# A change to a kernel

A Trainium2 kernel in Tile. Each change is traced through the code before it is run; then its result is given, and at the end why.

## The inputs

From the reference program:

~~~python
D_MODEL = 1024
BATCH = 1
SEQ = 256
DEPTH = 1
MIX_DIM = D_MODEL
HEAD_DIM = 64
ATTN_DIM = MIX_DIM // 2
N_ATTN_HEADS = ATTN_DIM // HEAD_DIM
POOL_DIM = MIX_DIM - ATTN_DIM
POOL_WINDOWS = (2, 4, 8, 16)
N_POOL_GROUPS = len(POOL_WINDOWS)
POOL_GROUP_DIM = POOL_DIM // N_POOL_GROUPS
Q_BLOCK = 128
IN_DIM = POOL_DIM + 3 * ATTN_DIM + N_ATTN_HEADS
N_EXPERT_GROUPS = 4
EXPERTS_PER_GROUP = 8
TOP_K = 2
D_EXPERT = D_MODEL // 2
PLE_DIM = 256
EPS = 1e-6
kernel_name = "hybrid_pool_fox_hmoe_ple"
_drawn_inputs = setup_inputs
def setup_inputs(seed: int = 0) -> dict:
    key = jax.random.key(seed)
    ks = jax.random.split(key, 24)
    L, D, H = DEPTH, D_MODEL, N_ATTN_HEADS
    G, E, F = N_EXPERT_GROUPS, EXPERTS_PER_GROUP, D_EXPERT
    nrm = lambda k, shape, fan_in: jax.random.normal(k, shape, jnp.float32) * (fan_in ** -0.5)
    gain = lambda k, shape: 1.0 + 0.02 * jax.random.normal(k, shape, jnp.float32)
    return {
        "x": jax.random.normal(ks[0], (BATCH, SEQ, D), jnp.float32),
        "p": jax.random.normal(ks[1], (L, BATCH, SEQ, PLE_DIM), jnp.float32),
        "g_mix": gain(ks[2], (L, D)),
        "w_in": nrm(ks[3], (L, D, IN_DIM), D),
        "b_f": jnp.linspace(1.0, 4.0, H, dtype=jnp.float32)[None, :] + 0.1 * jax.random.normal(ks[4], (L, H), jnp.float32),
        "w_pool": nrm(ks[5], (L, N_POOL_GROUPS, POOL_GROUP_DIM, POOL_GROUP_DIM), POOL_GROUP_DIM),
        "s_pool": gain(ks[6], (L, POOL_DIM)),
        "w_out": nrm(ks[7], (L, MIX_DIM, D), MIX_DIM),
        "g_ffn": gain(ks[8], (L, D)),
        "w_grp": nrm(ks[9], (L, D, G), D),
        "b_grp": 0.01 * jax.random.normal(ks[10], (L, G), jnp.float32),
        "w_rt": nrm(ks[11], (L, D, G * E), D),
        "b_rt": 0.01 * jax.random.normal(ks[12], (L, G * E), jnp.float32),
        "w_e_gate": nrm(ks[13], (L, G, E, D, F), D),
        "w_e_up": nrm(ks[14], (L, G, E, D, F), D),
        "w_e_down": nrm(ks[15], (L, G, E, F, D), F),
        "g_ple": gain(ks[16], (L, D)),
        "w_ple_gate": nrm(ks[17], (L, D, D), D),
        "w_ple_proj": nrm(ks[18], (L, PLE_DIM, D), PLE_DIM),
        "g_final": gain(ks[19], (D,)),
    }
def setup_inputs(seed=0):
    import zlib
    import numpy as np
    out = dict(_drawn_inputs(seed))
    spreads = {}
    factors = {'s_pool': 2.706,
     'b_grp': 8.0,
     'b_rt': 17.559,
     'g_ple': 64.0,
     'g_final': 8.009,
     'g_ffn': 3.869}
    for name, (base, spread) in spreads.items():
        noise = np.random.default_rng([zlib.crc32(name.encode()), seed]).standard_normal(out[name].shape)
        drawn = base * np.exp(spread * noise) if base else spread * noise
        out[name] = __import__('jax').numpy.asarray(drawn.astype(out[name].dtype))
    for name, factor in factors.items():
        out[name] = (out[name] * factor).astype(out[name].dtype)
    return out
~~~

## The kernel

This version passes the check below. Parts that the changes do not touch are left out, as marked.

~~~python
from contextlib import ExitStack
import concourse.bass as bass
import concourse.tile as tile
from concourse import mybir
from concourse.masks import make_identity
from concourse._compat import with_exitstack
F32 = mybir.dt.float32
F32R = mybir.dt.float32r
BF = mybir.dt.bfloat16
I32 = mybir.dt.int32
U32 = mybir.dt.uint32
AF = mybir.ActivationFunctionType
ALU = mybir.AluOpType
AX = mybir.AxisListType
PSUM = bass.MemoryType.PSUM
# ... lines 16 to 21 stand in the diff
    nc = tc.nc
    T, D = 256, 1024
    HD = 64
    NE, CAP, GCAP = 32, 32, 128
    NP, NQ = NE // 2, NE // 4
    const = ctx.enter_context(tc.tile_pool(name="const", bufs=1))
    big = ctx.enter_context(tc.tile_pool(name="big", bufs=1))
    wk = ctx.enter_context(tc.tile_pool(name="wk", bufs=1))
    st = ctx.enter_context(tc.tile_pool(name="st", bufs=1))
    psA = ctx.enter_context(tc.tile_pool(name="psA", bufs=2, space=PSUM))
    psB = ctx.enter_context(tc.tile_pool(name="psB", bufs=4, space=PSUM))
    def acc(name):
        return psA.tile([128, 512], F32, tag="acc", name=name)
    def tb_(name):
        return psA.tile([128, 512], F32, tag="t", name=name)
    def bankB(name):
        return psB.tile([128, 512], F32, tag="b", name=name)
    def region(i, name, dt=F32):
        return big.tile([128, 2048], dt, tag=f"R{i}", name=name)
    def halves(ids, name, rows):
        ts = [big.tile([128, 1024], F32, tag=f"R{i}", name=f"{name}{z}")
              .rearrange("p (k c) -> p k c", k=rows // 2) for z, i in enumerate(ids)]
        return ts, lambda r: ts[r // (rows // 2)][:, r % (rows // 2), :]
    def quarter(i, name, dt=F32):
        return big.tile([128, 1024], dt, tag=f"Q{i}", name=name)
    X = big.tile([128, 2, D], F32, tag="X", name="X")
    x_v = x[0].rearrange("(b p) d -> p b d", p=128)
    win_v = w_in[0].rearrange("(p k) c -> p k c", k=8)
    def by_cols(i, name, c0):
        ws = []
        for ch in range(2):
            w = region(i + ch, f"{name}{ch}").rearrange("p (k c) -> p k c", k=8)
# ... lines 54 to 61 left out
    nc.sync.dma_start(X[:, 0, :], x_v[:, 0, :])
    nc.sync.dma_start(X[:, 1, :], x_v[:, 1, :])
    for k2 in range(4):
        load_v(k2)
    wf = quarter(3, "wf")[:, 0:64].rearrange("p (k c) -> p k c", k=8)
    nc.sync.dma_start(wf, win_v[:, :, 2048:2056])
    sprow = quarter(1, "sprow")[0:4, 0:128]
    nc.sync.dma_start(sprow, s_pool[0].rearrange("(g p) -> g p", p=128))
    w_u = by_cols(10, "w_u", 0)
    rows = const.tile([1, 44], F32, name="rows")
    nc.sync.dma_start(rows[:, 0:8], b_f)
    nc.sync.dma_start(rows[:, 8:12], b_grp)
    nc.sync.dma_start(rows[:, 12:44], b_rt)
    w_q = by_cols(12, "w_q", 512)
    BD = region(7, "BD")
# ... lines 77 to 90 left out
    w_o = []
    for mh in range(4):
        w = region(16 + mh, f"w_o{mh}").rearrange("p (m d) -> p m d", m=2)
        nc.sync.dma_start(w, wo_v[:, 2 * mh:2 * mh + 2, :])
        w_o.append(w)
    ident = const.tile([128, 128], F32, name="ident")
# ... lines 97 to 103 stand in the diff
            nc.vector.tensor_scalar(v, sa, EPS, None, op0=ALU.add)
        else:
            nc.vector.tensor_scalar(v, sa, EPS, sb, op0=ALU.add, op1=ALU.add)
        yield
        nc.vector.tensor_scalar(z.bitcast(I32), v.bitcast(I32), -0.5, float(0x5F3759DF), op0=ALU.mult, op1=ALU.add)
        yield
        nc.vector.scalar_tensor_tensor(w, z, z, v, op0=ALU.mult, op1=ALU.mult)
        yield
        nc.vector.scalar_tensor_tensor(w, w, -10.0 / 3.0, w, op0=ALU.add, op1=ALU.mult)
        yield
        nc.vector.scalar_tensor_tensor(z, w, 5.0, z, op0=ALU.add, op1=ALU.mult)
# ... lines 115 to 123 stand in the diff
            steps = [g for g in steps if next(g, run) is not run]
    def rsqrt(*args):
        run(rsqrt_steps(*args))
    def sumsq(dst, src, name):
        junk = wk.tile([128, src.shape[1]], BF, tag="b", bufs=2, name=name)
        return nc.scalar.activation(junk, src, AF.Square, scale=D ** -0.5, accum_out=dst)
    def split(dst, src, parts=1):
        a = src.shape[1] if len(src.shape) == 3 else 1
        hi, lo = (dst[:, z * 1024:(z + 1) * 1024].rearrange("p (a b) -> p a b", a=a) for z in range(2))
        if a == 1:
            hi, lo = hi[:, 0, :], lo[:, 0, :]
        for i in range(parts):
            n = src.shape[1] // parts
            r = slice(i * n, (i + 1) * n)
            nc.scalar.copy(hi[:, r], src[:, r])
            nc.vector.tensor_tensor(lo[:, r], src[:, r], hi[:, r].bitcast(F32), op=ALU.subtract)
        return hi, lo
# ... lines 141 to 143 left out
    POOL_ORDER = (3, 2, 1, 0)
# ... lines 145 to 151 left out
    def split_upto(n):
        while nsplit[0] < min(n, len(pieces)):
            i = nsplit[0]
            nm, src = pieces[i]
            ready[nm] = split(region(2 + i % 3, "sp_" + nm, F32R), src, 2 if i == 0 else 1)
# ... lines 157 to 160 left out
    nc.gpsimd.affine_select(triu, ones, pattern=[[1, 128]], compare_op=ALU.is_ge, fill=0.0,
# ... lines 162 to 164 left out
    nc.gpsimd.affine_select(negm, negm, pattern=[[-1, 128]], compare_op=ALU.is_ge, fill=NEG,
# ... lines 166 to 168 left out
    for s in range(4):
        nc.vector.tensor_reduce(rsel[:, s:s + 1], id4[:, :, s, :], axis=AX.XY, op=ALU.add)
# ... lines 171 to 174 left out
    for i in range(2):
        for s in range(4):
            o = 4 * i + 8 * s
            nc.vector.tensor_reduce(hsel[:, i, s:s + 1], ident[:, o:o + 100:33], axis=AX.X, op=ALU.add)
# ... lines 179 to 197 left out
    for g, w in enumerate(WINDOWS):
        nc.gpsimd.tensor_scalar(ramp[:, g, :], ramp[:, g, :], float(w), None, op0=ALU.min)
    nc.vector.reciprocal(ramp, ramp)
    for g, w in enumerate(WINDOWS):
# ... lines 202 to 205 left out
    aTh = region(0, "aTh", F32R).rearrange("p (k t) -> p k t", k=8)
# ... lines 207 to 215 left out
    def x_split(ats, tb, kh, eng=nc.vector):
# ... lines 217 to 264 left out
    U = big.tile([128, 1024], F32, tag="R5b", name="U").rearrange("p (m t) -> p m t", m=4)
    for tb in range(2):
# ... lines 267 to 276 left out
    for tb in range(2):
# ... lines 278 to 284 left out
    def feature_block(nm, m):
        ps = bankB(f"ps_{nm}{m}")
# ... lines 287 to 291 left out
    def evacuate(ps, dst, m, scl=1.0):
# ... lines 293 to 295 left out
    def pool_group(g):
        u, src = U[:, g, :], U[:, g, :]
        for lv in range(g + 1):
            n = 1 << lv
            dst = BD[:, 512 + 256 * (lv % 2):768 + 256 * (lv % 2)]
            nc.gpsimd.tensor_copy(dst[:, 0:n], src[:, 0:n])
            nc.gpsimd.tensor_tensor(dst[:, n:T], src[:, n:T], src[:, 0:T - n], op=ALU.add)
            src = dst
        nc.gpsimd.tensor_tensor(src[:, 0:16], src[:, 0:16], ramp[:, g, :], op=ALU.mult)
        nc.gpsimd.tensor_scalar(src, src, 1.0 / WINDOWS[g], None, op0=ALU.mult)
        nc.gpsimd.tensor_tensor(u, src, u, op=ALU.subtract)
    def pool_map(g):
        ps = bankB(f"ps_y{g}")
# ... lines 309 to 312 left out
    ps = [feature_block("u", POOL_ORDER[i]) for i in range(2)]
# ... lines 314 to 316 left out
    for tb in range(2):
# ... lines 318 to 329 left out
    for tb in range(2):
# ... lines 331 to 334 left out
    for tb in range(2):
# ... lines 336 to 342 left out
    ps = feature_block("u", POOL_ORDER[2])
# ... lines 344 to 347 left out
    ps = feature_block("u", POOL_ORDER[3])
# ... lines 349 to 355 left out
    ps = feature_block("q", 0)
# ... lines 357 to 369 left out
        nc.vector.tensor_scalar(cpart, clo, lo, one, op0=ALU.mult, op1=ALU.add)
        nc.vector.scalar_tensor_tensor(c, chi, hi, cpart, op0=ALU.mult, op1=ALU.add)
# ... lines 372 to 374 left out
    for m in range(1, 4):
        ps = feature_block("q", m)
# ... lines 377 to 380 left out
    def scores(hp):
        S = [acc(f"S{2 * hp + s}") for s in range(2)]
        for c0, n, q0 in ((0, 128, 0), (128, 256, 128)):
            for s in range(2):
                hs = slice(64 * s, 64 * s + 64)
# ... lines 386 to 390 left out
            for s in range(2):
                r, i = (2 * hp + s) % 4, hp // 2
                rs = slice(32 * r, 32 * r + 32)
# ... lines 394 to 431 left out
        for c0, ps_, first, last in ((0, (0, 0), True, True), (128, (0, 1), True, False),
                                     (128, (1, 2), False, True)):
# ... lines 434 to 441 left out
    def out_proj(m, tbs=(0, 1), dhs=(0, 1)):
# ... lines 443 to 445 left out
        for tb in tbs:
            ts = slice(tb * 128, (tb + 1) * 128)
            l = (cTh[m // 4][:, m % 4, ts], cTl[m // 4][:, m % 4, ts])
            for dh in dhs:
                ds = slice(dh * 512, (dh + 1) * 512)
# ... lines 451 to 454 left out
    for m in range(4):
        ps = feature_block("k", m)
# ... lines 457 to 489 left out
    orr0 = wk.tile([128, 2, 128], F32, tag="c1", name="or0")
# ... lines 491 to 494 left out
    def add_mixed(tb, dh, eng=nc.vector):
        xs = X[:, tb, dh * 512:(dh + 1) * 512]
# ... lines 497 to 604 left out
    xgs, sws = {}, {}
    xgs[0] = quarter(0, "xg0").rearrange("p (k s) -> p k s", k=8)
    first_gain(range(4))
    for tb in range(2):
# ... lines 609 to 613 left out
    for tb in range(2):
# ... lines 615 to 637 left out
    def token_places():
        for tb in range(2):
# ... lines 640 to 645 left out
        for tb in range(2):
# ... lines 647 to 651 left out
        nc.vector.tensor_reduce(cmx[:, 0:1], pct[:, 0:32], axis=AX.X, op=ALU.max)
        nc.vector.tensor_reduce(cmx[:, 1:2], pct[:, 32:36], axis=AX.X, op=ALU.max)
# ... lines 654 to 658 left out
        nc.vector.tensor_scalar(ovi, most[0:1, :], float(CAP), None, op0=ALU.is_gt)
# ... lines 660 to 663 left out
        for tb in range(2):
# ... lines 665 to 669 left out
    queue = [("8a", "8b"), ("9a", "9b"), 10, 11, 12, 13, 14, 15, 0, 1, 7, 16, 17, 6, 18, 19, 2, 3, 4, ("5a", "5b")]
    def stream(name, src):
        i = queue.pop(0)
        rows = src.shape[1]
        if isinstance(i, tuple):
            ts, row = halves(i, name, rows)
            for z, t in enumerate(ts):
                nc.sync.dma_start(t, src[:, z * rows // 2:(z + 1) * rows // 2, :])
            return i, row
        w = region(i, name).rearrange("p (k c) -> p k c", k=rows)
        nc.sync.dma_start(w, src)
        return i, lambda r: w[:, r, :]
    def whole_region():
        return queue.pop(next(n for n, i in enumerate(queue) if not isinstance(i, tuple)))
    first = [None, None]
    def load_first(z):
        t = quarter(3 - z, f"w_first{z}").rearrange("p (k f) -> p k f", k=2)
        nc.sync.dma_start(t, wg_v[0, :, 2 * z:2 * z + 2, :])
        first[z] = t
    def load_last():
        gu, dn, used = {}, {}, []
        for j in range(2):
# ... lines 692 to 696 left out
            for h in range(2):
                part = wd_v[e, :, :, 512 * h:512 * h + 512] if j else wd_v[e, :, 2 * h:2 * h + 2, :]
                dn[j, h] = stream(f"wd{e}{h}", part)[1]
        queue.extend(used)
        return gu, dn
    def load_pair(pi):
# ... lines 703 to 706 left out
        for kh in range(2):
            for nm, v in (("g", wg_v), ("u", wu_v)):
                for j, e in enumerate(es):
# ... lines 710 to 717 left out
        for ch in range(2):
            for j, e in enumerate(es):
                i, dn[j, ch] = stream(f"wd{e}{ch}", wd_v[e, :, 2 * ch:2 * ch + 2, :])
                used.append(i)
        if pi == 0:
            used[0:2] = [("8a", "9a"), ("8b", "9b")]
        queue.extend(used)
        return gu, dn
# ... lines 726 to 732 stand in the diff
        for tb in range(2):
            nc.vector.tensor_scalar(pg_[:, tb, :], place1, place[:, tb, g:g + 1], None, op0=ALU.is_equal)
        return pg_
    def compact(g):
        pg_ = in_group(g)
        pa = tb_(f"aux{g}p")
        for tb in range(2):
            nc.tensor.matmul(pa[:, 0:19], lhsT=pg_[:, tb, :], rhs=aux[:, tb, g, :], start=tb == 0, stop=tb == 1)
        auxc[g] = st.tile([128, 19], F32, tag="auxc", bufs=2, name=f"auxc{g}")
        nc.vector.tensor_copy(auxc[g], pa[:, 0:19])
        Xc[g] = xrows[:, (g % 2) * 1024:(g % 2 + 1) * 1024]
        for dh in range(2):
            px = tb_(f"xc{g}{dh}")
            ds = slice(dh * 512, (dh + 1) * 512)
            for tb in range(2):
                nc.tensor.matmul(px, lhsT=pg_[:, tb, :], rhs=X[:, tb, ds], start=tb == 0, stop=tb == 1)
            nc.scalar.copy(Xc[g][:, ds], px)
    def row_numbers(g):
        rowi[g] = st.tile([128, 1], I32, name=f"rowi{g}")
        free = small(g)[:, 0:1]
        nc.vector.tensor_scalar(free, auxc[g][:, 1:2], -1.0, 1.0, op0=ALU.mult, op1=ALU.add)
        nc.vector.scalar_tensor_tensor(rowi[g], free, past, auxc[g][:, 0:1], op0=ALU.mult, op1=ALU.add)
    def one_hots(q):
        a, e = auxc[q // 2], 11 + 4 * (q % 2)
        oo = wk.tile([128, 2, 128], F32, tag="c1", name=f"oq{q}")
# ... lines 758 to 762 left out
    def gather(q, kh, orr):
        if q not in xgs:
            xgs[q] = quarter((0, 2)[q % 2], f"xg{q}").rearrange("p (k s) -> p k s", k=8)
        pg = tb_(f"pgx{q}{kh}")
        for k4 in range(4):
            nc.tensor.matmul(pg[:, k4 * 128:(k4 + 1) * 128], lhsT=Xc[q // 2][:, 4 * kh + k4::8], rhs=orr,
                             start=True, stop=True)
        nc.vector.tensor_tensor(xgs[q][:, 4 * kh:4 * kh + 4, :], pg.rearrange("p (k t) -> p k t", k=4),
                                gf[:, 4 * kh:4 * kh + 4, None].to_broadcast([128, 4, 128]), op=ALU.mult)
    def scatter_weights(q, oq):
        oc = wk.tile([128, 128], F32, tag="c2", name=f"oc{q}")
        e = 3 + 4 * (q % 2)
        nc.vector.tensor_tensor(oc.rearrange("p (e s) -> p e s", e=4), oq.rearrange("p (e s) -> p e s", e=4),
                                auxc[q // 2][:, e:e + 4, None].to_broadcast([128, 4, 32]), op=ALU.mult)
        pw = tb_(f"sw{q}p")
        nc.tensor.transpose(pw[:, 0:128], oc, ident)
        sws[q] = wk.tile([128, 128], F32, tag="k", bufs=3, name=f"sw{q}")
        nc.scalar.copy(sws[q], pw[:, 0:128])
    pair_w = load_pair(0)
    def gate_up(pi, kh, gu, pg):
        xg = xgs[pi // 2]
        for k in range(4 * kh, 4 * kh + 4):
            for c in range(4):
                j = c % 2
                sl = 64 * (pi % 2) + 32 * j
                nc.tensor.matmul(pg[32 * c:32 * c + 32, :], lhsT=xg[:, k, sl:sl + 32],
                                 rhs=gu["gu"[c // 2], j, kh](k % 4), start=k == 0, stop=k == 7,
                                 tile_position=(0, 32 * c))
    def hidden(pi, pg):
        act = wk.tile([128, 512], F32, tag="a", bufs=3, name=f"act{pi}")
# ... lines 793 to 795 left out
    def hidden_transposes(pi, act):
        pa = tb_(f"pa{pi}")
# ... lines 798 to 800 left out
        at = wk.tile([128, 4, 64], F32, tag="b", bufs=2, name=f"at{pi}")
        nc.vector.tensor_copy(at, pa[:, :256].rearrange("p (c s) -> p c s", c=4))
        return at
    def down(pi, act, dn, between=None):
# ... lines 805 to 807 left out
        pd = acc(f"pd{pi}")
        for c in range(4):
            for gI in range(4):
                j, dh = gI % 2, gI // 2
                nc.tensor.matmul(pd[32 * gI:32 * gI + 32, :], lhsT=at[:, c, 32 * j:32 * j + 32],
                                 rhs=dn[j, c // 2](c % 2)[:, dh * 512:(dh + 1) * 512],
                                 start=c == 0, stop=c == 3, tile_position=(0, 32 * gI))
        return pd
    def stack(pi, pd, ys):
        rs = slice(64 * (pi % 2), 64 * (pi % 2) + 64)
        nc.scalar.copy(ys[rs, 0:512], pd[0:64, :])
        nc.vector.tensor_copy(ys[rs, 512:1024], pd[64:128, :])
    Ys = {}
    def scatter(q, ys):
        g, last = q // 2, q == NQ - 2
        if q % 2 == 0:
            Ys[g] = [bankB(f"Y{g}{dh}") for dh in range(2)]
        for dh in range(2):
            nc.tensor.matmul(Ys[g][dh], lhsT=sws[q], rhs=ys[:, dh * 512:(dh + 1) * 512],
                             start=q % 2 == 0, stop=q % 2 == 1 or last)
    def load_embedding():
        p_in = wk.tile([128, 2, 256], F32, tag="b", bufs=2, name="p_in")
        nc.sync.dma_start(p_in, p[0, 0].rearrange("(b p) e -> p b e", p=128))
        i, wpp = stream("wpp", w_ple_proj[0].rearrange("(k p) c -> p k c", p=128))
        queue.append(i)
        return p_in, wpp
    def embedding(p_in, wpp):
        psp = tb_("ps_p")
# ... lines 836 to 839 left out
        pT = wk.tile([128, 2, T], F32, tag="a", bufs=3, name="pT")
        nc.vector.tensor_copy(pT, psp.rearrange("p (k t) -> p k t", k=2))
        for i in range(4):
            ps = tb_(f"pp{i}")
            for k in range(2):
                nc.tensor.matmul(ps, lhsT=pT[:, k, (i // 2) * 128:(i // 2 + 1) * 128],
                                 rhs=wpp(k)[:, (i % 2) * 512:(i % 2 + 1) * 512], start=k == 0, stop=k == 1)
            nc.scalar.copy(PP[:, i // 2, (i % 2) * 512:(i % 2 + 1) * 512], ps)
# ... lines 848 to 851 left out
    p0, p1 = queue[0:8], queue[8:20]
    queue[0:20] = p1[0:4] + p0[0:4] + p1[4:8] + p0[4:8] + p1[8:12]
    pgs0 = [acc(f"pg{pi}") for pi in range(2)]
# ... lines 855 to 858 left out
        for tb in range(2):
# ... lines 860 to 867 left out
    yss = {0: quarter(1, "ys0")}
    pd = down(0, act0, pws[0][1])
    act1 = hidden(1, pgs0[1])
    stack(0, pd, yss[0])
    pd = down(1, act1, pws[1][1])
    xrows = region(whole_region(), "xrows")
    compact(0)
    oq, orr = one_hots(0)
    scatter_weights(0, oq)
    oq, orr = one_hots(1)
    stack(1, pd, yss[0])
    for kh in range(2):
# ... lines 880 to 885 stand in the diff
        q, k = m // 2, m % 2
        return slice(256 * q + k, 256 * (q + 1), 2)
    def last_gain():
        nc.gpsimd.dma_start(gfB[0:1, :], g_final.rearrange("(o d) -> o d", o=1))
        pgs_ = [tb_(f"gfb{dh}") for dh in range(2)]
# ... lines 891 to 897 stand in the diff
            nc.vector.tensor_add(xs, xs, Ys[g][dh])
    def half_norm(g):
        half_squares(g)
        half_root(g)
    def half_squares(g, dhs=range(2)):
        for dh in dhs:
            sumsq(small(g)[:, 1 + dh:2 + dh], Xc[g][:, dh * 512:(dh + 1) * 512], f"sq3{g}{dh}")
# ... lines 905 to 911 stand in the diff
    def turn(g, mh):
        hT = fins[g][:, 0:1024].rearrange("p (m t) -> p m t", m=8)
        pt = tb_(f"ht{g}{mh}")
        for m4 in range(4):
            nc.tensor.transpose(pt[:, m4 * 128:(m4 + 1) * 128], Xc[g][:, chunk2(4 * mh + m4)], ident)
        nc.vector.tensor_tensor(hT[:, 4 * mh:4 * mh + 4, :], pt.rearrange("p (m t) -> p m t", m=4),
                                gpm[:, 4 * mh:4 * mh + 4, None].to_broadcast([128, 4, 128]), op=ALU.mult)
        hTs[g] = hT
    def z_direct(g, ms):
        n = 4 if g == LG else 2
        if g not in Z:
            Z[g] = [bankB(f"Z{g}{i}") for i in range(n)]
        c = 1024 // n
        for m in ms:
            for i in range(n):
                nc.tensor.matmul(Z[g][i][:, 0:c], lhsT=hTs[g][:, m, :], rhs=wpg[m // 2](m % 2)[:, c * i:c * i + c],
                                 start=m == 0, stop=m == 7 and g != LG)
    def embedding_rows(g, dh):
        if dh == 0:
            ings[g] = in_group(g)
            PPc[g] = fins[g][:, 1024:2048]
        ds = slice(dh * 512, (dh + 1) * 512)
        pp = tb_(f"ppc{g}{dh}")
# ... lines 935 to 954 stand in the diff
                                     bounds_check=T - 1, oob_is_err=False)
    def dense_path():
        tD = region(r_ht, "tD").rearrange("p (k t) -> p k t", k=8)
        for tb in range(2):
            for kh in range(2):
                pt = tb_(f"td{tb}{kh}")
                for k4 in range(4):
                    nc.tensor.transpose(pt[:, k4 * 128:(k4 + 1) * 128], X[:, tb, 4 * kh + k4::8], ident)
                nc.vector.tensor_copy(tD[:, 4 * kh:4 * kh + 4, tb * 128:(tb + 1) * 128],
                                      pt.rearrange("p (k t) -> p k t", k=4))
        dgd = wk.tile([128, 2, 128], F32, tag="c0", name="dgd")
        prd = tb_("prd")
        for tb in range(2):
            nc.vector.tensor_scalar(dgd[:, tb, :], ident, r2[:, tb:tb + 1], None, op0=ALU.mult)
            nc.tensor.matmul(prd[:, tb * 128:(tb + 1) * 128], lhsT=ones, rhs=dgd[:, tb, :], start=True, stop=True)
        rbd = wk.tile([128, T], F32, tag="c1", name="rbd")
# ... lines 971 to 975 left out
        with tc.For_i(0, NE, 1) as e:
            aD = [wk.tile([128, 2, T], F32, tag="b", bufs=2, name=f"aD{z}") for z in range(2)]
            for c in range(4):
                ph = [acc(f"ph{c}{j}") for j in range(2)]
                for j in range(2):
                    wgu = quarter(1 + j, f"wgu{c}{j}").rearrange("p (k f) -> p k f", k=8)
                    nc.gpsimd.dma_start(wgu, wgu_v[j][bass.ds(e, 1), :, :, c * 128:(c + 1) * 128]
# ... lines 983 to 990 left out
            nc.vector.tensor_copy(cc, comb[:, :, bass.ds(e, 1)].rearrange("p b o -> p (b o)"))
            for dh in range(2):
                pdd = [tb_(f"pdd{dh}{tb}") for tb in range(2)]
                for c in range(4):
                    wdc = wk.tile([128, 512], F32, tag="a", bufs=3, name=f"wdc{dh}{c}")
                    nc.gpsimd.dma_start(wdc, wd_v[bass.ds(e, 1), :, c, dh * 512:(dh + 1) * 512]
# ... lines 997 to 1000 left out
                for tb in range(2):
                    xs = X[:, tb, dh * 512:(dh + 1) * 512]
                    nc.vector.scalar_tensor_tensor(xs, pdd[tb], cc[:, tb:tb + 1], xs, op0=ALU.mult, op1=ALU.add)
        hD = region(r_ht, "hD").rearrange("p (m t) -> p m t", m=8)
        for tb in range(2):
            for mh in range(2):
                pt = tb_(f"hd{tb}{mh}")
                for m4 in range(4):
                    nc.tensor.transpose(pt[:, m4 * 128:(m4 + 1) * 128], X[:, tb, chunk2(4 * mh + m4)], ident)
                nc.vector.tensor_tensor(hD[:, 4 * mh:4 * mh + 4, tb * 128:(tb + 1) * 128],
                                        pt.rearrange("p (m t) -> p m t", m=4),
                                        gpm[:, 4 * mh:4 * mh + 4, None].to_broadcast([128, 4, 128]), op=ALU.mult)
        sD = st.tile([128, 2, 4], F32, name="sD")
        for tb in range(2):
# ... lines 1015 to 1021 stand in the diff
                zD = acc(f"zd{tb}{dh}")
                for m in range(8):
                    nc.tensor.matmul(zD, lhsT=hD[:, m, tb * 128:(tb + 1) * 128], rhs=wpg[m // 2](m % 2)[:, ds],
                                     start=m == 0, stop=m == 7)
                sg = wk.tile([128, 512], F32, tag="a", bufs=3, name=f"sgd{tb}{dh}")
                nc.scalar.activation(sg, zD, AF.Tanh, scale=rD[:, 0:1])
# ... lines 1028 to 1034 stand in the diff
                                               op1=ALU.mult)
        nc.gpsimd.dma_start(out[0].rearrange("(b p) d -> p b d", p=128), X)
    def new_quad(q):
        oqs[q] = one_hots(q)
    oqs = {}
    yTs, zls, ysl, zsl = {}, {}, {}, {}
    def half_of(pi):
        return slice(64 * (pi % 2), 64 * (pi % 2) + 64)
    def gained(pi):
        yTs[pi] = wk.tile([128, 8, 64], F32, tag="a", bufs=3, name=f"yT{pi}")
        pt = tb_(f"yt{pi}")
        rs = half_of(pi)
        for m in range(8):
            nc.tensor.transpose(pt[:, m * 64:(m + 1) * 64], yss[pi // 2][rs, chunk2(m)], ident[rs, rs])
        nc.vector.tensor_tensor(yTs[pi], pt.rearrange("p (m s) -> p m s", m=8),
                                gpm[:, :, None].to_broadcast([128, 8, 64]), op=ALU.mult)
    def z_rows(pi, ms=range(8)):
        if ms[0] == 0:
            zls[pi] = acc(f"zl{pi}")
        for m in ms:
            for dh in range(2):
                nc.tensor.matmul(zls[pi][64 * dh:64 * dh + 64, :], lhsT=yTs[pi][:, m, :],
                                 rhs=wpg[m // 2](m % 2)[:, dh * 512:(dh + 1) * 512],
# ... lines 1058 to 1082 stand in the diff
        scatter(q, yss[q])
    todo = {pi: [[], [], [], []] for pi in range(2, NP - 1)}
    def plan(pi, *places):
        for have, new in zip(todo[pi], places):
            have.extend(new)
# ... lines 1088 to 1122 stand in the diff
            f()
    for pi in range(2, NP - 1):
        gu, dn = pair_w
        if pi == 2:
            PP = region(whole_region(), "PP").rearrange("p (b d) -> p b d", b=2)
            emb = load_embedding()
        if pi == 4:
            wpg = load_gate()
            r_ht = whole_region()
            gfB = quarter(3, "gfB")
        if pi == 8:
            fill(pi, 0)
            in_order.close()
            with tc.If(rv > 0):
                dense_path()
            in_order.enter_context(tc.manual_schedule(engines=ordered))
        pair_w = load_pair(pi + 1)
        pg = acc(f"pg{pi}")
        gate_up(pi, 0, gu, pg)
        if pi != 8:
            fill(pi, 0)
        if pi % 2 == 0:
            yss[pi // 2] = quarter(1, f"ys{pi // 2}")
        gate_up(pi, 1, gu, pg)
        act = hidden(pi, pg)
        fill(pi, 1)
        pd = down(pi, act, dn, lambda: fill(pi, 2))
        stack(pi, pd, yss[pi // 2])
        fill(pi, 3)
    pi, Q = NP - 1, NQ - 1
    gu, dn = pair_w
# ... lines 1154 to 1162 stand in the diff
        if kh == 0:
            pgs[j] = acc(f"pg{pi}{j}")
        for k in range(4 * kh, 4 * kh + 4):
            for c in range(4):
                nc.tensor.matmul(pgs[j][32 * c:32 * c + 32, 0:256], lhsT=xgs[Q][:, k, rows_of(j)],
                                 rhs=gu["gu"[c // 2], j, kh](k % 4)[:, 256 * (c % 2):256 * (c % 2) + 256],
                                 start=k == 0, stop=k == 7, tile_position=(0, 32 * c))
    def hidden1(j):
        a = acts[j] = wk.tile([128, 256], F32, tag="a", bufs=3, name=f"act{pi}{j}")
        nc.scalar.activation(a[64:128, :], pgs[j][0:64, 0:256], AF.Silu)
        nc.vector.tensor_mul(a[64:128, :], a[64:128, :], pgs[j][64:128, 0:256])
    def hidden_transposes1(j):
        pa = tb_(f"pa{pi}{j}")
        for c in range(2):
            nc.tensor.transpose(pa[:, c * 64:(c + 1) * 64], acts[j][64:128, c * 128:(c + 1) * 128],
                                ident[64:128, 64:128])
# ... lines 1179 to 1206 stand in the diff
                             start=False, stop=False)
    def gained1(j, dh):
        if pi not in yTs:
            yTs[pi] = wk.tile([128, 8, 64], F32, tag="a", bufs=3, name=f"yT{pi}")
        pt = tb_(f"yt{pi}{j}{dh}")
        nc.tensor.transpose(pt[:, 0:128], wide[:, j, dh, :], ident)
        nc.vector.tensor_tensor(yTs[pi][:, 4 * dh:4 * dh + 4, 32 * j:32 * j + 32],
                                pt[:, 0:128].rearrange("p (m s) -> p m s", m=4),
                                gpm[:, 4 * dh:4 * dh + 4, None].to_broadcast([128, 4, 32]), op=ALU.mult)
    def z_rows1(j, ms):
        if ms[0] == 0:
            zl1[j] = acc(f"zl{pi}{j}")
        for m in ms:
            for g in range(4):
                nc.tensor.matmul(zl1[j][32 * g:32 * g + 32, 0:256], lhsT=yTs[pi][:, m, 32 * j:32 * j + 32],
                                 rhs=wpg[m // 2](m % 2)[:, 256 * g:256 * g + 256],
                                 start=m == 0, stop=m == 7, tile_position=(0, 32 * g))
    gate_up1(0, 0)
    z_direct(LG, (6, 7))
    gate_up1(0, 1)
    hidden1(0)
    z_rows(pi - 1, range(2))
    hidden_transposes1(0)
# ... lines 1230 to 1248 stand in the diff
    hidden1(1)
    z_scatter(range(2))
    hidden_transposes1(1)
# ... lines 1252 to 1277 stand in the diff
_OUTS = [((1, 256, 1024), 'float32')]
def kernel(**inputs):
    import numpy as _np
    import concourse.bacc as _bacc
    import concourse.tile as _tile
# ... lines 1283 to 1286 left out
    for name in _INS:
        a = _np.ascontiguousarray(inputs[name])
        arrays[f"in_{name}_dram"] = a
        args.append(nc.dram_tensor(f"in_{name}_dram", a.shape, _mybir.dt.from_np(a.dtype), kind="ExternalInput").ap())
    for i, (shape, dtype) in enumerate(_OUTS):
        dt = _mybir.dt.from_np(_np.dtype(dtype))
        args.append(nc.dram_tensor(f"out_{i}_dram", shape, dt, kind="ExternalOutput").ap())
# ... lines 1294 to 1297 left out
~~~

## The check

Each version is built for the chip and then run in the instruction-level simulator with its race detector on. The run must end, and the outputs must be finite and agree with the reference within bounds. A version can fail by a data race, a semaphore race, a deadlock, NaN or inf, wrong values, a read of memory that it has not written, or a refusal by the build. The simulator fills memory that was never written with NaN and refuses most reads of bytes that still belong to an earlier tile. Tile gives a tile its slot at its first write; tiles of one tag take their slots in the order in which the code first writes them, while other ready work may be reordered; a deadlock over slots is found when the kernel is built.

## Change 1, to the kernel above

~~~diff
--- before.py
+++ after.py
@@ -16,6 +16,7 @@
 NEG = -1.0e30
 EPS = 1e-6
 WINDOWS = (2, 4, 8, 16)
+RAW = -27.0 / 1024.0
 @with_exitstack
 def layer_kernel(ctx, tc, x, p, g_mix, w_in, b_f, w_pool, s_pool, w_out, g_ffn, w_grp, b_grp,
                  w_rt, b_rt, w_e_gate, w_e_up, w_e_down, g_ple, w_ple_gate, w_ple_proj, g_final, out):
@@ -97,7 +98,7 @@
     make_identity(nc, ident)
     ones = const.tile([128, 128], F32, name="ones")
     nc.gpsimd.memset(ones, 1.0)
-    def rsqrt_steps(dst, sa, sb, name, times=1.0):
+    def rsqrt_steps(dst, sa, sb, name, raw=False):
         t = st.tile([128, 3], F32, tag="rs", bufs=3, name=name)
         v, w, z = (t[:, i:i + 1] for i in range(3))
         if sb is None:
@@ -115,9 +116,10 @@
         yield
         nc.vector.scalar_tensor_tensor(w, z, z, v, op0=ALU.mult, op1=ALU.mult)
         yield
-        nc.vector.scalar_tensor_tensor(z, w, -64.0 / 3.0, z, op0=ALU.add, op1=ALU.mult)
-        yield
-        nc.vector.tensor_scalar(dst, z, -27.0 / 1024.0 * times, None, op0=ALU.mult)
+        nc.vector.scalar_tensor_tensor(dst if raw else z, w, -64.0 / 3.0, z, op0=ALU.add, op1=ALU.mult)
+        if not raw:
+            yield
+            nc.vector.tensor_scalar(dst, z, RAW, None, op0=ALU.mult)
     def run(*steps):
         steps = list(steps)
         while steps:
@@ -726,7 +728,7 @@
     Xc, auxc, rowi, smalls = {}, {}, {}, {}
     def small(g):
         if g not in smalls:
-            smalls[g] = st.tile([128, 8], F32, name=f"small{g}")
+            smalls[g] = st.tile([128, 9], F32, name=f"small{g}")
         return smalls[g]
     def in_group(g):
         pg_ = wk.tile([128, 2, 128], F32, tag="c0", name=f"ing{g}")
@@ -880,6 +882,7 @@
         gather(1, kh, orr)
     scatter_weights(1, oq)
     gpm = gp.rearrange("p q k -> p (q k)")
+    nc.gpsimd.tensor_scalar(gpm, gpm, 0.5 * RAW, None, op0=ALU.mult)
     hTs, PPc, Z, r3, ings = {}, {}, {}, {}, {}
     LG = 3
     def chunk2(m):
@@ -891,7 +894,7 @@
         for dh in range(2):
             nc.tensor.matmul(pgs_[dh], lhsT=ones[0:1, :], rhs=gfB[0:1, dh * 512:(dh + 1) * 512], start=True, stop=True)
         for dh in range(2):
-            nc.scalar.copy(gfB[:, dh * 512:(dh + 1) * 512], pgs_[dh])
+            nc.scalar.activation(gfB[:, dh * 512:(dh + 1) * 512], pgs_[dh], AF.Copy, scale=RAW)
     def add_rows(g):
         for dh in range(2):
             xs = Xc[g][:, dh * 512:(dh + 1) * 512]
@@ -905,7 +908,7 @@
     def half_root(g):
         s = small(g)[:, 1:3]
         r3[g] = small(g)[:, 3:4]
-        rsqrt(r3[g], s[:, 0:1], s[:, 1:2], f"r3s{g}", 0.5)
+        rsqrt(r3[g], s[:, 0:1], s[:, 1:2], f"r3s{g}", True)
     def fin_tile(g):
         return (big.tile([128, 2048], F32, tag="X", name=f"fin{g}") if g == LG else region(r_ht, f"fin{g}"))
     fins = {}
@@ -935,20 +938,24 @@
         for tb in range(2):
             nc.tensor.matmul(pp, lhsT=ings[g][:, tb, :], rhs=PP[:, tb, ds], start=tb == 0, stop=tb == 1)
         nc.scalar.activation(PPc[g][:, ds], pp, AF.Copy, scale=0.5)
-    def finish(g, sg, o):
-        n = len(Z[g])
-        c = 1024 // n
+    def gates(g):
+        c = 1024 // len(Z[g])
+        for i, z in enumerate(Z[g]):
+            nc.scalar.activation(fins[g][:, c * i:c * i + c], z[:, 0:c], AF.Tanh, scale=r3[g])
+    def finish(g, o):
+        sg, n = fins[g][:, 0:1024], len(Z[g])
+        us = [slice(1024 // n * i, 1024 // n * (i + 1)) for i in range(n)]
         hs = [slice(dh * 512, (dh + 1) * 512) for dh in range(2)]
-        s4, r4 = small(g)[:, 4:6], small(g)[:, 6:7]
-        for i in range(n):
-            nc.scalar.activation(sg[:, c * i:c * i + c], Z[g][i][:, 0:c], AF.Tanh, scale=r3[g])
-        for dh in range(2):
-            nc.vector.scalar_tensor_tensor(sg[:, hs[dh]], sg[:, hs[dh]], 1.0, PPc[g][:, hs[dh]], op0=ALU.add,
-                                           op1=ALU.mult)
-            nc.vector.tensor_add(Xc[g][:, hs[dh]], Xc[g][:, hs[dh]], sg[:, hs[dh]])
-            sumsq(s4[:, dh:dh + 1], Xc[g][:, hs[dh]], f"sq4{g}{dh}")
+        s4, r4 = small(g)[:, 4:8], small(g)[:, 8:9]
+        for i, u in enumerate(us):
+            nc.vector.scalar_tensor_tensor(sg[:, u], sg[:, u], 1.0, PPc[g][:, u], op0=ALU.add, op1=ALU.mult)
+            nc.vector.tensor_add(Xc[g][:, u], Xc[g][:, u], sg[:, u])
+            sumsq(s4[:, i:i + 1], Xc[g][:, u], f"sq4{g}{i}")
         nc.vector.tensor_tensor(o[:, hs[0]], Xc[g][:, hs[0]], gfB[:, hs[0]], op=ALU.mult)
-        rsqrt(r4, s4[:, 0:1], s4[:, 1:2], f"r4s{g}")
+        if n == 4:
+            nc.vector.tensor_add(s4[:, 0:1], s4[:, 0:1], s4[:, 1:2])
+            nc.vector.tensor_add(s4[:, 0:1], s4[:, 0:1], s4[:, 2:3])
+        rsqrt(r4, s4[:, 0:1], s4[:, n - 1:n], f"r4s{g}", True)
         nc.scalar.activation(o[:, hs[0]], o[:, hs[0]], AF.Copy, scale=r4)
         nc.vector.scalar_tensor_tensor(o[:, hs[1]], Xc[g][:, hs[1]], r4, gfB[:, hs[1]], op0=ALU.mult, op1=ALU.mult)
         nc.gpsimd.indirect_dma_start(out[0], bass.IndirectOffsetOnAxis(ap=rowi[g].bitcast(U32), axis=0), o, None,
@@ -1015,7 +1022,7 @@
             for dh in range(2):
                 sumsq(sD[:, tb, dh:dh + 1], X[:, tb, dh * 512:(dh + 1) * 512], f"sqd{tb}{dh}")
             rD = st.tile([128, 2], F32, name=f"rD{tb}")
-            rsqrt(rD[:, 0:1], sD[:, tb, 0:1], sD[:, tb, 1:2], f"rd3{tb}", 0.5)
+            rsqrt(rD[:, 0:1], sD[:, tb, 0:1], sD[:, tb, 1:2], f"rd3{tb}", True)
             for dh in range(2):
                 ds = slice(dh * 512, (dh + 1) * 512)
                 xs = X[:, tb, ds]
@@ -1028,7 +1035,7 @@
                 nc.vector.scalar_tensor_tensor(sg, sg, 1.0, PP[:, tb, ds], op0=ALU.add, op1=ALU.mult)
                 nc.vector.scalar_tensor_tensor(xs, sg, 0.5, xs, op0=ALU.mult, op1=ALU.add)
                 sumsq(sD[:, tb, 2 + dh:3 + dh], xs, f"sqe{tb}{dh}")
-            rsqrt(rD[:, 1:2], sD[:, tb, 2:3], sD[:, tb, 3:4], f"rd4{tb}")
+            rsqrt(rD[:, 1:2], sD[:, tb, 2:3], sD[:, tb, 3:4], f"rd4{tb}", True)
             for dh in range(2):
                 ds = slice(dh * 512, (dh + 1) * 512)
                 nc.vector.scalar_tensor_tensor(X[:, tb, ds], X[:, tb, ds], rD[:, 1:2], gfB[:, ds], op0=ALU.mult,
@@ -1058,25 +1065,24 @@
                                  start=m == 0, stop=m == 7, tile_position=(0, 64 * dh))
         if ms[-1] == 7:
             stack(pi, zls[pi], zs)
-    swq = sw1 = w = zs = last_o = None
+    sw1 = zs = last_o = oq1 = None
     def last_slots():
-        nonlocal swq, sw1, w, zs, last_o
-        last = region(r_ht, "last")
-        zs, last_o = last[:, 0:1024], last[:, 1024:2048]
-        w = st.tile([128, 2], F32, name="w")
-        nc.vector.tensor_reduce(w[:, 0:1], sws[NQ - 1], axis=AX.X, op=ALU.add)
-        swq = wk.tile([128, 128], F32R, tag="k", bufs=3, name="swq")
-        nc.vector.tensor_scalar(swq, sws[NQ - 1], 0.0, None, op0=ALU.is_gt)
+        nonlocal oq1
         oq1 = wk.tile([128, 128], F32, tag="c0", name="oq1")
-        ps = tb_("sw1p")
         nc.vector.tensor_tensor(oq1.rearrange("p (g s) -> p g s", g=4),
                                 auxc[LG][:, 18:19, None].to_broadcast([128, 4, 32]),
                                 slot1[:, None, :].to_broadcast([128, 4, 32]), op=ALU.is_equal)
+        nc.vector.tensor_scalar(oq1, oq1, auxc[LG][:, 10:11], None, op0=ALU.mult)
+    def last_weights():
+        nonlocal sw1
+        ps = tb_("sw1p")
         nc.tensor.transpose(ps[:, 0:128], oq1, ident)
-        nc.tensor.matmul(ps[:, 128:129], lhsT=oq1, rhs=auxc[LG][:, 10:11], start=True, stop=True)
-        sw1 = wk.tile([128, 128], F32R, tag="c1", name="sw1")
+        sw1 = wk.tile([128, 128], F32, tag="c1", name="sw1")
         nc.scalar.copy(sw1, ps[:, 0:128])
-        nc.scalar.copy(w[:, 1:2], ps[:, 128:129])
+    def last_rows_home():
+        nonlocal zs, last_o
+        last = region(r_ht, "last")
+        zs, last_o = last[:, 0:1024], last[:, 1024:2048]
     def new_fin(g):
         fins[g] = fin_tile(g)
     def scatter_q(q):
@@ -1088,35 +1094,37 @@
     def zs_of(g, *ms):
         return [lambda m=m: z_direct(g, (m,)) for m in ms]
     def quad_rows(q):
-        return ([lambda: new_quad(q), lambda: gather(q, 0, oqs[q][1])], [lambda: gather(q, 1, oqs[q][1])],
-                [lambda: scatter_weights(q, oqs[q][0])])
+        return ([lambda: gather(q, 0, oqs[q][1])], [lambda: gather(q, 1, oqs[q][1]),
+                                                    lambda: scatter_weights(q, oqs[q][0])])
     def group_body(g):
-        plan(4 * g + 2, [lambda: scatter_q(2 * g), lambda: row_numbers(g)])
         if g < LG:
-            plan(4 * g + 3, [lambda: compact(g + 1)], *quad_rows(2 * g + 2))
+            plan(4 * g + 2, [lambda: scatter_q(2 * g), lambda: row_numbers(g)])
+            plan(4 * g + 3, [lambda: compact(g + 1), lambda: new_quad(2 * g + 2)], *quad_rows(2 * g + 2))
     def group_ends(g):
         p, e = 4 * g, g - 1
         rows = quad_rows(2 * g + 1)
-        plan(p, [lambda: scatter_q(2 * g - 1)], rows[0], rows[1] + [lambda: add_rows(e)],
-             rows[2] + [lambda: new_fin(e), lambda: turn(e, 0), lambda: turn(e, 1), lambda: half_norm(e)])
+        plan(p, [lambda: scatter_q(2 * g - 1), lambda: new_quad(2 * g + 1), lambda: add_rows(e)], rows[0], rows[1],
+             [lambda: e < LG - 1 and new_fin(e), lambda: turn(e, 0), lambda: turn(e, 1), lambda: half_norm(e)])
         emb2 = [lambda dh=dh: embedding_rows(e, dh) for dh in range(2)]
-        end = [lambda: finish(e, fins[e][:, 0:1024], fins[e][:, 1024:2048])]
-        if g == LG:
-            plan(p, [], [], [], zs_of(e, 0, 1))
-            plan(p + 1, zs_of(e, 2, 3, 4), zs_of(e, 5), zs_of(e, 6), zs_of(e, 7) + emb2 + end)
-        else:
+        end = [lambda: gates(e), lambda: finish(e, fins[e][:, 1024:2048])]
+        if g < LG:
             plan(p + 1, zs_of(e, 0, 1, 2), zs_of(e, 3), zs_of(e, 4), zs_of(e, 5, 6, 7))
             plan(p + 2, [], emb2[:1], emb2[1:], end)
+        else:
+            plan(p, [], [], [], zs_of(e, 0, 1, 2))
+            plan(p + 1, zs_of(e, 3, 4), zs_of(e, 5), zs_of(e, 6), zs_of(e, 7) + end[:1])
+            plan(p + 2, [], [], end[1:])
     for g in range(4):
         group_body(g)
         if g:
             group_ends(g)
     plan(2, [], [], [], [lambda: embedding(*emb)])
     plan(4, [], [], [], [last_gain])
-    plan(11, [], [], [], [lambda: new_fin(LG), lambda: embedding_rows(LG, 0), lambda: embedding_rows(LG, 1),
-                          lambda: row_numbers(LG)])
-    plan(14, [lambda: add_rows(LG), last_slots, lambda: turn(LG, 0), lambda: turn(LG, 1)] + zs_of(LG, 0),
-         zs_of(LG, 1, 2), zs_of(LG, 3), zs_of(LG, 4, 5) + [lambda: gained(14)])
+    plan(11, [], [], [], [lambda g=g, dh=dh: (dh or new_fin(g), embedding_rows(g, dh))
+                          for g in (LG - 1, LG) for dh in range(2)] + [lambda: row_numbers(LG)])
+    plan(13, [], [], [], [last_slots, lambda: scatter_q(NQ - 2), lambda: add_rows(LG), last_weights])
+    plan(14, [lambda: turn(LG, 0), lambda: turn(LG, 1)] + zs_of(LG, 0, 1),
+         zs_of(LG, 2), zs_of(LG, 3), zs_of(LG, 4, 5) + [last_rows_home, lambda: gained(14)])
     rv = nc.values_load(ovi[0:1, 0:1], min_val=0, max_val=1)
     def fill(pi, n):
         for f in todo[pi][n]:
@@ -1154,9 +1162,7 @@
     ys, Zl = yss[Q], Z[LG]
     pgs, acts, ats1, zl1 = {}, {}, {}, {}
     wide = last_o[:, 0:512].rearrange("p (j d c) -> p j d c", j=2, d=2)
-    zhl = quarter(0, "zhl", F32R)
-    yhl = region(queue.pop(0), "yhl", F32R).rearrange("p (n m c) -> p n m c", n=2, m=8)
-    zh, zlo = zhl[:, 0:256], zhl[:, 256:512]
+    zw = quarter(0, "zw")[:, 0:256]
     def rows_of(j):
         return slice(half_of(pi).start + 32 * j, half_of(pi).start + 32 * j + 32)
     def gate_up1(j, kh):
@@ -1179,28 +1185,25 @@
         ats1[j] = wk.tile([128, 2, 64], F32, tag="b", bufs=2, name=f"at{pi}{j}")
         nc.vector.tensor_copy(ats1[j], pa[:, 0:128].rearrange("p (c s) -> p c s", c=2))
     def down1(j, dh, rhs):
-        pd = acc(f"pd{pi}{j}{dh}")
+        pd = (tb_ if dh else acc)(f"pd{pi}{j}{dh}")
         for c in range(4):
             for g in range(4):
                 nc.tensor.matmul(pd[32 * g:32 * g + 32, 0:128],
                                  lhsT=ats1[j][:, c % 2, 32 * (c // 2):32 * (c // 2) + 32],
                                  rhs=rhs(c)[:, chunk2(g)], start=c == 0, stop=c == 3, tile_position=(0, 32 * g))
-        nc.scalar.activation(wide[:, j, dh, :], pd[:, 0:128], AF.Copy, scale=w[:, 1:2] if j else 1.0)
-    def pair_of(d, src):
-        hi, lo = d
-        nc.scalar.copy(hi, src)
-        nc.vector.tensor_tensor(lo, src, hi.bitcast(F32), op=ALU.subtract)
-    def last_rows(dh):
+        nc.scalar.copy(wide[:, j, dh, :], pd[:, 0:128])
+    def last_rows(j, dh):
         for g in range(4):
-            pair_of([yhl[rows_of(1), n, 4 * dh + g, :] for n in range(2)], wide[32 * g:32 * g + 32, 1, dh, :])
+            o, i = ys[rows_of(j), chunk2(4 * dh + g)], wide[32 * g:32 * g + 32, j, dh, :]
+            if j and g % 2:
+                nc.scalar.copy(o, i)
+            else:
+                (nc.vector if j else nc.gpsimd).tensor_copy(o, i)
     def y_last(dh):
+        ds = slice(dh * 512, (dh + 1) * 512)
         pys = tb_(f"yl{dh}")
-        for n in range(2):
-            nc.tensor.matmul(pys, lhsT=swq, rhs=yhl[:, n, 4 * dh:4 * dh + 4, :], start=n == 0, stop=n == 1)
-        return pys
-    def add_last(dh, pys):
-        xs = Xc[LG][:, dh * 512:(dh + 1) * 512].rearrange("p (q c k) -> p q k c", q=2, k=2)
-        nc.vector.tensor_add(xs, xs, pys.rearrange("p (q k c) -> p q k c", q=2, k=2))
+        nc.tensor.matmul(pys, lhsT=sws[Q], rhs=ys[:, ds], start=True, stop=True)
+        nc.vector.tensor_add(Xc[LG][:, ds], Xc[LG][:, ds], pys)
     def z_scatter(gs):
         for g in gs:
             nc.tensor.matmul(Zl[g][:, 0:256], lhsT=sws[Q][0:96, :], rhs=zs[0:96, 256 * g:256 * g + 256],
@@ -1230,19 +1233,14 @@
     z_rows(pi - 1, range(2, 3))
     for dh in range(2):
         down1(0, dh, lambda c: dn[0, c // 2](c % 2)[:, 512 * dh:512 * dh + 512])
-    z_rows(pi - 1, range(3, 8))
+    z_rows(pi - 1, range(3, 5))
     for dh in range(2):
         gained1(0, dh)
-        for g in range(4):
-            nc.gpsimd.tensor_copy(ys[rows_of(0), chunk2(4 * dh + g)], wide[32 * g:32 * g + 32, 0, dh, :])
+        last_rows(0, dh)
+    z_rows(pi - 1, range(5, 8))
     z_rows1(0, range(4))
     gate_up1(1, 0)
     z_rows1(0, range(4, 8))
-    for m in range(0, 8, 2):
-        src = ys[0:96, 128 * m:128 * m + 256].rearrange("p (c k) -> p k c", k=2)
-        hi, lo = (yhl[0:96, n, m:m + 2, :] for n in range(2))
-        nc.scalar.activation(hi, src, AF.Copy, scale=w[0:96, 0:1])
-        nc.vector.scalar_tensor_tensor(lo, src, w[0:96, 0:1], hi.bitcast(F32), op0=ALU.mult, op1=ALU.subtract)
     for g in range(4):
         nc.scalar.copy(zs[rows_of(0), 256 * g:256 * g + 256], zl1[0][32 * g:32 * g + 32, 0:256])
     gate_up1(1, 1)
@@ -1252,26 +1250,25 @@
     down1(1, 0, dn[1, 0])
     z_scatter(range(2, 4))
     gained1(1, 0)
-    last_rows(0)
+    last_rows(1, 0)
     down1(1, 1, dn[1, 1])
     z_rows1(1, (0, 1))
     gained1(1, 1)
-    ys0 = y_last(0)
-    last_rows(1)
-    add_last(0, ys0)
+    last_rows(1, 1)
+    y_last(0)
+    half_squares(LG, (0,))
     z_rows1(1, (2, 3))
-    ys1 = y_last(1)
+    y_last(1)
+    half_squares(LG, (1,))
     z_rows1(1, range(4, 8))
-    add_last(1, ys1)
-    half_squares(LG)
-    pair_of((zh, zlo), zl1[1][:, 0:256])
     half_root(LG)
+    nc.scalar.copy(zw, zl1[1][:, 0:256])
     for g in range(4):
         rs = slice(32 * g, 32 * g + 32)
-        for n, part in enumerate((zh, zlo)):
-            nc.tensor.matmul(Zl[g][:, 0:256], lhsT=sw1[rs, :], rhs=part[rs, :], start=False, stop=n == 1,
-                             tile_position=(32 * g, 0))
-    finish(LG, fins[LG][:, 0:1024], last_o)
+        nc.tensor.matmul(Zl[g][:, 0:256], lhsT=sw1[rs, :], rhs=zw[rs, :], start=False, stop=True,
+                         tile_position=(32 * g, 0))
+    gates(LG)
+    finish(LG, last_o)
     in_order.close()
 _INS = ['x', 'p', 'g_mix', 'w_in', 'b_f', 'w_pool', 's_pool', 'w_out', 'g_ffn', 'w_grp', 'b_grp',
         'w_rt', 'b_rt', 'w_e_gate', 'w_e_up', 'w_e_down', 'g_ple', 'w_ple_gate', 'w_ple_proj', 'g_final']
~~~

### Trace

1. The hunks, in order.
- `RAW` added; `rsqrt_steps` gains `raw`, which drops the last multiply.
- `small` grows from 8 to 9 columns.
- `gpm` is scaled in place on GpSimd by `0.5 * RAW`; `gfB` is scaled by `RAW` on evacuation.
- `half_root` and both dense `rsqrt` calls become raw.
- `finish` splits into `gates` and `finish`, with `s4` at columns 4:8 and `r4` at 8:9.
- `last_slots` splits into three: `oq1` (tag c0), `sw1` (c1, now F32, PSUM tag t), `last` (region `r_ht`).
- The plan is rearranged: `todo[pi][n]` for pairs 3 to 14.
- The tail drops the float32r pairs; `zw` takes Q0; `down1` with dh=1 uses tag t; `last_rows` writes `ys`; `y_last` uses `sws[Q]`; single fp32 matmuls go into `Zl`.

2. Scale factors. A raw root is rsqrt/RAW. The gate was tanh(0.5·rsqrt·Z). Every printed path into Z carries `gpm` once (`turn`, `gained`, `gained1`, `hD`), so Z'·r' = (0.5·RAW·Z)(rsqrt/RAW), the same value. The output is X·(rsqrt/RAW)·(RAW·g), also unchanged. `last_gain` runs at (4,3), before the dense path at pair 8 and the first `finish`. The writer of `gp` is left out; its printed readers all go through `gpm`, first at `turn(0,0)` in (4,3), after the scaling.

3. `finish` sums. For n=2: `s4` columns 0 and 1 are written and `rsqrt` reads 0 and n−1=1. For n=4: columns 0..3 are written, 0 += 1, 0 += 2, and `rsqrt` adds 3. `small` columns: 0 free, 1:3 squares, 3 `r3`, 4:8, 8; nine in all. With `o` = `PPc` (g<3), `o[:, hs[0]]` is written after the loop has read all of `PPc`.

4. The new plan, run by hand.
- (3,0) compact 1, new_quad 2; (3,1) gather 2/0; (3,2) gather 2/1, scatter_weights 2.
- (4,0) scatter_q 1, new_quad 3, add_rows 0; (4,1), (4,2) gathers of quad 3; (4,3) new_fin 0, turn, half_norm, last_gain.
- (5,·) Z0, m 0..7; (6,0) scatter_q 2, row_numbers 1; (6,1), (6,2) embedding rows 0; (6,3) gates 0, finish 0.
- Pairs 7 to 10 repeat this one group up.
- (11,0) compact 3, new_quad 6; (11,3) new_fin 2, embedding 2, new_fin 3, embedding 3, row_numbers 3.
- (12,0) scatter_q 5, new_quad 7, add_rows 2; (12,3) turn 2, half_norm 2, Z2 m 0..2.
- (13,·) Z2 m 3..7, gates 2, last_slots, scatter_q 6, add_rows 3, last_weights.
- (14,0) turn 3, Z3 m 0, 1; (14,2) Z3 m 3 or finish 2 in plan order: finish 2 first; (14,3) Z3 m 4, 5, last_rows_home, gained 14.

5. Are the data ready? `gate_up(4)` reads `xgs[2]`, complete at (3,2). Pair 14 reads `xgs[7]`, complete at (12,2). `scatter_q(6)` at (13,3) needs `yss[6]` from `stack(12)` and `stack(13)`; `fill(pi, 3)` follows `stack`. With `last = q == NQ - 2`, q=6 starts and stops Y3 alone, and quad 7 is added by `y_last`. `compact(3)` overwrites the half `Xc[1]`, whose last reader `finish(1)` is at (10,3). `auxc3` (bufs 2) replaces `auxc1`, last read at (6,0).

6. Is Q0 or Q2 rewritten early? `xg2` takes Q0 at (3,1) after pairs 0, 1 read `xg0`; `xg3` takes Q2 at (4,1) after `gate_up(3)`. `zw` takes Q0 after `xg6`, last read in pair 13.

7. Tag b of `psB`, four slots. Y0 (2) at the first scatter_q; freed by add_rows 0 at (4,0). Z0 (2) at (5,0), Y1 (2) at (6,0): four. Z0 freed at (6,3), Y1 at (8,0). Last group: Y2 from (10,0) to (12,0); Z2 from (12,3) to gates 2 at (13,3); Y3 at (13,3) freed by add_rows 3; Z3 needs all four at (14,0), and both holders have their readers earlier in every queue. No cycle.

8. Region `r_ht` and tag X. `fin1` is last read by the indirect DMA of finish 1 at (10,3); `fin2` is first written at (11,3). `last` is first written in the tail (`wide`, `zs`), after finish 2 at (14,2). The dense tiles `tD`, `hD` sit between `fin0` (done at (6,3)) and `fin1` (written at (8,3)). `fin3` replaces X; the last readers of X are `compact(3)` at (11,0) and the dense path at pair 8. `new_fin(LG-1)` is skipped in (12,3) by `e < LG - 1`, so `PPc[2]` and `hTs[2]` share one tile.

9. Tags c0 and c1, one slot each. `ing2`, `ing3` at (11,3): each is read by both halves before the next is written. `oq1` follows at (13,3). `sw1` replaces `oq7`, whose readers are at (12,1) and (12,2). In each planned quad `oo` is read by both gathers and `scatter_weights` before the next `new_quad`. Part of `one_hots` is left out. Tag k, three slots: sw q is freed at scatter_q q; at (12,2) sw5 is already released, leaving sw6, sw7.

10. Weights in the tail. Before, `wide[:, 1]` carried `w[:, 1:2]` and `sw1` was one-hot. Now `oq1` is multiplied by `auxc[LG][:, 10:11]` (column 3+4+3, the last expert of quad 7), so `sw1` is weighted and `wide` is not. `y_last` contracts `sws[Q]` (weighted) with unweighted `ys`. Rows of `ys`: 0:64 from `stack(14)`, 64:96 from `last_rows(0, ·)`, 96:128 from `last_rows(1, dh)` before `y_last(dh)`. Columns: `chunk2(4dh+g)` for g=0..3 covers 512dh..512dh+511 in natural order, as `Xc[LG][:, ds]` needs. Slots without a token meet zero weights and finite rows.

11. Legality. `last_rows` copies are single-input SBUF to SBUF, 32 partitions at starts 0/32/64/96; the GpSimd form is the moved old line and touches no PSUM. `tensor_add(Xc, Xc, pys)` has one PSUM input. `tensor_scalar(oq1, oq1, auxc…)` has all operands at partition 0. The final matmuls have `sw1[rs]` and `zw[rs]`, both F32, at row tile 32g, each into its own tile `Zl[g]`; the Trainium skill, "PSUM — Partial Sum Buffer", forbids two row tiles in one bank at once, and four live tiles avoid that. Each Z3 bank has `start` only at m=0 and one `stop=True`.

12. Tags t and acc in the tail. `pd1510` (acc), `yt` (t), `pd1511` (t), `zl151` (acc, replaces `pg151`, read in `hidden1(1)`), `yt`, `yl0`, `yl1`: each t tile has its reader issued before the second allocation after it. `pd1501` is copied at once. In `down1`, four column tiles each start their own quadrant of the bank. `zw` is written from all 128 partitions of `zl1[1]` after m=7, before its matmuls.

13. Removed blocks. `yhl`, `zhl`, `swq`, `w` lose writers and readers together; `queue.pop(0)` was the last use of the queue in the printed tail. No hand-placed wait goes with them. `last_o[:, 0:512]` is overwritten in `finish(LG)` after the readers of `wide`, within one tile.

14. Weighing. No printed line gives a fault. The riskiest access is the first write of the four Z3 banks at (14,0); it is closed by `end[:1]` and `add_rows(LG)` in (13,3), which release Z2 and Y3 earlier. The next is the read of all 128 rows of `ys` in `y_last`, closed by `last_rows(1, dh)`. Remaining doubt lies in the lines left out, the engines under `manual_schedule` and `gp`. The version is expected to pass.

Verdict before the run: it passes the check (chance of passing: 77 in 100).

### Result

The version deadlocked.

~~~text
DeadlockException: Deadlock detected!
Tile rbd_2473 (needed by I-2441, BassTileConditionalBlock from kernel.py::1144) is waiting for a slot of tag 'c1' of pool 'wk' (bufs=1); all of that tag's slots are held by oq5_2435.
Tile wg1900_2774 (needed by I-2776, InstDMACopy from kernel.py::679) is waiting for a slot of tag 'R8b' of pool 'big' (bufs=1); all of that tag's slots are held by wg1600_2305.
Tile wg1901_2775 (needed by I-2777, InstDMACopy from kernel.py::679) is waiting for a slot of tag 'R9b' of pool 'big' (bufs=1); all of that tag's slots are held by wg1601_2306.
Tile wu180_2778 (needed by I-2779, InstDMACopy from kernel.py::682) is waiting for a slot of tag 'R10' of pool 'big' (bufs=1); all of that tag's slots are held by wg170_2309.
Tile wu190_2780 (needed by I-2781, InstDMACopy from kernel.py::682) is waiting for a slot of tag 'R16' of pool 'big' (bufs=1); all of that tag's slots are held by wu160_2311.
Tile wg181_2782 (needed by I-2783, InstDMACopy from kernel.py::682) is waiting for a slot of tag 'R13' of pool 'big' (bufs=1); all of that tag's slots are held by wu170_2313.
Tile wg191_2784 (needed by I-2785, InstDMACopy from kernel.py::682) is waiting for a slot of tag 'R14' of pool 'big' (bufs=1); all of that tag's slots are held by wg161_2315.
Tile wu181_2786 (needed by I-2787, InstDMACopy from kernel.py::682) is waiting for a slot of tag 'R19' of pool 'big' (bufs=1); all of that tag's slots are held by wg171_2317.
Tile wu191_2788 (needed by I-2789, InstDMACopy from kernel.py::682) is waiting for a slot of tag 'R2' of pool 'big' (bufs=1); all of that tag's slots are held by wu161_2319.
Tile wd180_2790 (needed by I-2791, InstDMACopy from kernel.py::682) is waiting for a slot of tag 'R3' of pool 'big' (bufs=1); all of that tag's slots are held by wu171_2321.
Tile wd190_2792 (needed by I-2793, InstDMACopy from kernel.py::682) is waiting for a slot of tag 'R4' of pool 'big' (bufs=1); all of that tag's slots are held by wd160_2323.
[cut]
~~~

## Trying a fix

No step found this. `rbd` needs the only `c1` slot of pool `wk`, still held by `oq5`. `group_ends(2)` now puts `new_quad(5)` in place (8,0). At pair 8 `fill(pi, 0)` runs before `tc.If(rv > 0)`, but the readers of `oq5`, the two gathers and `scatter_weights(5)`, stand at (8,1) and (8,2), after the block. The block waits for their release and they wait for the block. Before the change `new_quad` stood beside its first gather at (8,1). The visible weight lines follow: the loads for experts 18 and 19 wait on tiles of 16 and 17, which `gate_up(8)` and `down(8)` read after the block. The list is cut. `oq5` must be first written after the block. Places (4,0) and (12,0) have no block between writer and readers, so only quad 5 moves.

~~~diff
--- before.py
+++ after.py
@@ -1104,5 +1104,7 @@
         p, e = 4 * g, g - 1
         rows = quad_rows(2 * g + 1)
-        plan(p, [lambda: scatter_q(2 * g - 1), lambda: new_quad(2 * g + 1), lambda: add_rows(e)], rows[0], rows[1],
+        new = [lambda: new_quad(2 * g + 1)]
+        early, late = ([], new) if p == 8 else (new, [])
+        plan(p, [lambda: scatter_q(2 * g - 1)] + early + [lambda: add_rows(e)], late + rows[0], rows[1],
              [lambda: e < LG - 1 and new_fin(e), lambda: turn(e, 0), lambda: turn(e, 1), lambda: half_norm(e)])
         emb2 = [lambda dh=dh: embedding_rows(e, dh) for dh in range(2)]
~~~

Quad 4 has finished with `c1` at (7,2), so `rbd` finds the slot free, and `oq5` follows it at (8,1) before its first gather. No other tile printed in (8,0) is kept across the block in a tag that the printed dense lines use. The patch adds no tile and no space. The remaining risk is a second fault that this early stop hid, in the tail or under the left-out lines; the walk of the `acc`, `t` and `a` slots shows none. Chance of passing: 80 in 100.

The patched version passed the check.

The run confirms that the block can be scheduled once `new_quad(5)` stands behind it, and no second fault showed in the check; the patched version was not run on a chip. That the gathers and `scatter_weights(5)` read `oq5` rests on the left-out return of `one_hots`. The patch cures the fault. It gives up the early `new_quad` for quad 5 alone.

## Why change 1 failed

A block that allocates from a tag needs a free slot of it, so tiles live across the block must not hold every slot; with the one slot of `c1`, no tile of that tag may be live across the block. The rule comes from the code and the message: the block is scheduled as one unit, and here the readers placed behind it wait for the block, so they cannot release the tile first. Before the change `new_quad` stood with its first gather in (8,1), and no such tile was live when the block was reached.

On a chip. The build stops while the instructions are being ordered, so no program exists and nothing reaches a chip.

The trace in hindsight. Step 4 dismissed the deciding pair with "Pairs 7 to 10 repeat this one group up", although the loop treats pair 8 apart: `if pi == 8: fill(pi, 0)` precedes the `tc.If`. Step 9 compared `oo` only with "the next `new_quad`" and with `sw1`, and left out the printed `rbd = wk.tile([128, T], F32, tag="c1", name="rbd")` in `dense_path`, another user of c1. Step 8 checked the block for `r_ht` and X alone. Writing out (8,0), then the block, then (8,1) would have shown where `oq5` is live.

Step 14's "No printed line gives a fault" is false.

To carry over. When a change moves work between plan places around a `tc.If` block, list every tag allocated inside the block and check that the tiles of that tag first written before the block and still used after it leave as many slots as the block needs. In a one-slot tag there may be no such tile. Run the specially handled loop trip by hand rather than by analogy with the others.
